# A change to a kernel

A Trainium2 kernel in raw Bass. Each change is traced through the code before it is run; then its result is given, and at the end why.

## The inputs

From the reference program:

~~~python
D_MODEL = 2048
BATCH = 1
SEQ = 512
DEPTH = 1
GMLP_CHUNK = 128
GMLP_GROUPS = 4
GMLP_GROUP_DIM = 128
GMLP_WIDTH = GMLP_GROUPS * GMLP_GROUP_DIM
DN_HEADS = 8
DN_HEAD_DIM = 128
DN_WIDTH = DN_HEADS * DN_HEAD_DIM
DN_CONV = 4
DN_CHUNK = 64
XA_HEADS = 4
XA_HEAD_DIM = 128
XA_WIDTH = XA_HEADS * XA_HEAD_DIM
N_MEM = 256
MIX_WIDTH = GMLP_WIDTH + DN_WIDTH + XA_WIDTH
EPS = 1e-6
SEG_WIDTHS = (GMLP_WIDTH, GMLP_WIDTH, GMLP_WIDTH,
              DN_WIDTH, DN_WIDTH, DN_WIDTH, DN_WIDTH, DN_HEADS, DN_HEADS,
              XA_WIDTH, XA_WIDTH)
IN_WIDTH = sum(SEG_WIDTHS)
SPLIT_POINTS = tuple(sum(SEG_WIDTHS[:i + 1]) for i in range(len(SEG_WIDTHS) - 1))
CHUNK = 64
Q_BLOCK = 128
HEAD_DIM = 128
D_MIX = D_MODEL
D_SB = D_MIX // 2
D_CH = D_MIX - D_SB
N_HEADS_SB = D_SB // HEAD_DIM
N_HEADS_CH = D_CH // HEAD_DIM
LEFT_CHUNKS = 8
BAND = LEFT_CHUNKS + 1
REL_CLIP = 256
N_REL = REL_CLIP + CHUNK
D_IN = 4 * D_SB + 4 * D_CH
NORM_EPS = 1e-6
NEG_BIG = -1e30
def setup_inputs(seed=0):
    out = dict(first_inputs(seed))
    for name, value in second_inputs(seed + 1).items():
        if name != "x":
            out[name + "_2"] = value
    return out
def setup_inputs(seed=0):
    import zlib
    import numpy as np
    out = dict(_drawn_inputs(seed))
    spreads = {}
    factors = {'gmlp_ln_g': 4.169,
     'gmlp_ln_b': 3.996,
     'gmlp_bs': 3.055,
     'mem_norm_g': 8.0,
     'norm_g_2': 6.546,
     'q_norm_g_2': 8.0,
     'k_norm_g_2': 8.0,
     'rel_bias_2': 8.0}
    for name, (base, spread) in spreads.items():
        noise = np.random.default_rng([zlib.crc32(name.encode()), seed]).standard_normal(out[name].shape)
        drawn = base * np.exp(spread * noise) if base else spread * noise
        out[name] = __import__('jax').numpy.asarray(drawn.astype(out[name].dtype))
    for name, factor in factors.items():
        out[name] = (out[name] * factor).astype(out[name].dtype)
    return out
~~~

## The kernel

This version passes the check below. Parts that the changes do not touch are left out, as marked.

~~~python
from contextlib import ExitStack
import numpy as np
import concourse.bass as bass
from concourse import mybir
P = 128
S = 512
D = 2048
KT = D // P
NB = S // P
EPS = 1e-6
SCALE = float(P) ** -0.5
NEG = -1e30
GM, DN, XA, MEM = 4, 8, 4, 256
# ... lines 14 to 19 left out
U_DN = U_X + 2 * XA
U_ZU = U_DN + 4 * DN
U_O1 = U_ZU + 2 * GM
U_D2 = U_O1 + KT
U_O2 = U_D2 + 8 * DN
U_END = U_O2 + KT
# ... lines 26 to 33 left out
C_LN, C_MEM, C_FIN, C_LN2 = 0, KT, 2 * KT, 3 * KT
# ... lines 35 to 39 left out
C_ALL = C_EVEN + LEVELS
# ... lines 41 to 47 left out
        self.eng, self.sem, self.base, self.n = eng, sem, 0, 0
# ... lines 49 to 58 left out
def build(nc, w, w_ab, xT, memT, rows_in, consts, negatives, params, ws_t, bs_b, ln_rows, rel, x1_dram, rows_dram, outT):
    with ExitStack() as ctx:
# ... lines 61 to 65 left out
        raw = [sb(f"raw{i}", [P, KT * P]) for i in range(2)]
        w_hi = [sb(f"w_hi{i}", [P, KT * P], F32R) for i in range(2)]
        w_lo = [sb(f"w_lo{i}", [P, KT * P], F32R) for i in range(2)]
# ... lines 69 to 78 left out
        par = sb("par", [P, C_ALL])
# ... lines 80 to 86 left out
        pb = [ctx.enter_context(nc.psum_tensor(f"pb{i}", [P, S], F32)) for i in range(6)]
# ... lines 88 to 90 left out
        Y, E, SS, SQ = tl(0), tl(1), tl(2), tl(3)
# ... lines 92 to 108 left out
        LB, SPB, WB = (scratch[:, i * S:i * S + NB * (NB + 1) // 2 * P] for i in (9, 12, 15))
# ... lines 110 to 117 left out
        MEMRAW, XR = tl(4, 8), tl(15)
# ... lines 119 to 136 left out
        AB = 2 * DN
        def pair(a, two):
            return a.rearrange("p (r two t) -> p r two t", two=2, t=P)[:, :, two, :]
        def turned(a):
            return pair(a, 1)[:, :, ::-1]
# ... lines 142 to 148 left out
        def bits(base, k):
            return par[:, base + k:base + k + 1]
# ... lines 151 to 155 left out
        def v3(a):
            return a.rearrange("p (c t) -> p c t", t=P)
        UP = [0, 512, 896, 1152]
        UN = [S - P * b for b in range(NB)]
# ... lines 160 to 169 stand in the diff
            dn_y dn_sig dn_s dn_sq dn_sl dn_ss dn_r dn_n
            rows_t rows_out rows_in eg kb dec_in dec_e kk at ai tp kbg m_lvl y_ps yt u_ps u_sb w_ps xy
            ks_ps vd vn_ps vn o_ps s_ps st o_sq o_sl o_ss o_r qg
# ... lines 173 to 179 stand in the diff
        @block.sync
        def _(sp):
            def load(u, slot):
                sp.dma_start(raw[slot][:, :], w[u]).then_inc(sem[f"w_in{slot}"], 16)
            def piece(u, f, n=1):
                c = slice(f * S, (f + n) * S)
                return sp.dma_start(raw[u][:, c], w[u][:, c])
            def mem(k, n, done):
                m = slice(k * MEM, (k + n) * MEM)
                sp.dma_start(MEMRAW[:, m], memT[:, m]).then_inc(sem[done], 16)
            piece(0, 0).then_inc(sem["early_in0"], 16)
            mem(0, 2, "par_in")
            mem(2, 2, "mem_in1")
            for f in (1, 2, 3):
                piece(0, f).then_inc(sem[f"early_in{f}"], 16)
            piece(1, 0).then_inc(sem["next_in"], 16)
            mem(4, 4, "mem_in2")
            piece(1, 1, 3).then_inc(sem["w_in1"], 16)
            mem(8, 4, "mem_in3")
            for u in (2, 3):
                sp.wait_ge(sem["hi"], 4 * (u - 1))
                sp.wait_ge(sem["lo"], 4 * (u - 1))
# ... lines 202 to 212 stand in the diff
        @block.gpsimd
        def _(pool):
            def rows(h):
                for j, row in enumerate((GROW, BROW)):
# ... lines 217 to 221 left out
            def x_rows(i):
                if i >= 2:
                    pool.wait_ge(sem["row_sq"], i - 1)
# ... lines 225 to 229 left out
            pool.dma_start(WAB, w_ab).then_inc(sem["wab_in"], 16)
# ... lines 231 to 249 left out
            for j in range(2):
                for q in range(NB):
                    t = slice(q * 32, (q + 1) * 32)
# ... lines 253 to 256 left out
            def head(h, last=False):
                pool.wait_ge(sem["at"], h + 1)
                for k in range(LEVELS):
                    if k >= 2:
                        pool.wait_ge(sem["xy"], LEVELS * h + k - 1)
                    nc.gpsimd.tensor_tensor(v3(blk(ML, NB * (k % 2), 2)), pair(AT, 0),
                                            C[f"level{k}"].rearrange("p (c t) -> p c t", c=1).broadcast_to([P, 2, P]),
# ... lines 264 to 270 left out
            with pool.Fori(0, DN - 1) as h:
# ... lines 272 to 277 left out
            with pool.Fori(0, KT // 2 - 1) as i:
# ... lines 279 to 286 left out
            pool.dma_start(BIAS, rel[0]).then_inc(sem["b_bias"], 16)
            with pool.Fori(1, DN) as h:
                pool.wait_ge(sem["b_add"], NB * h)
                pool.dma_start(BIAS, rel[h]).then_inc(sem["b_bias"], 16)
# ... lines 291 to 298 stand in the diff
            pool.wait_ge(sem["evac"], U_O2 + KT - 1)
            pool.dma_start(outT[KT - 2], blk(OUTS, 0, NB)).then_inc(sem["o2_st0"], 16)
            for s in range(2):
                pool.wait_ge(sem[f"o2_st{s}"], 8 * KT - 16 * s)
        @block.scalar
        def _(act):
            st = Steps(act, sem["act_steps"])
            A = nc.scalar.activation
            def hi(u, slot, mid=None):
                act.wait_ge(sem[f"w_in{slot}"], 8 * u + 8 * slot)
                act.wait_ge(sem["unit"], u - 1)
                for q in range(4):
                    c = slice(q * S, (q + 1) * S)
                    A(w_hi[slot][:, c], raw[slot][:, c], ACT.Copy).then_inc(sem["hi"], 1)
                    if mid and q == 0:
                        mid()
            def sigmoid(ready, n, done):
                act.wait_ge(sem[ready], n)
                st.then(A(E, SS, ACT.Exp, scale=-1.0))
                st.then(A(E, E, ACT.Ln, bias=1.0))
                A(E, E, ACT.Exp, scale=-1.0).then_inc(sem[done], 1)
# ... lines 320 to 322 left out
            def rsqrt(dst, src, scale, ready, n, done):
                act.wait_ge(sem[ready], n)
                st.then(A(dst, src, ACT.Ln, bias=eps[:, 0:1], scale=scale))
                A(dst, dst, ACT.Exp, scale=-0.5).then_inc(sem[done], 1)
            def operand_hi(k, n=S):
                t = bass.ds(k * n, n) if not isinstance(k, int) else slice(k * n, (k + 1) * n)
                A(act_hi[:, t], big[:, t], ACT.Copy).then_inc(sem["act_hi"], 1)
            act.preload_act_table_set("natural_log_exp_and_others")
            act.dma_start(par[:, :], params).then_inc(sem["par_in"], 16)
            act.wait_ge(sem["init"], 1)
            def piece(u, f):
                c = slice(f * S, (f + 1) * S)
                A(w_hi[u][:, c], raw[u][:, c], ACT.Copy).then_inc(sem["hi"], 1)
            def mem_hi(k0, n, done, at=16):
                act.wait_ge(sem[done], at)
                for k in range(k0, k0 + n):
                    A(memory(k)[:, 0:MEM], MEMRAW[:, k * MEM:(k + 1) * MEM], ACT.Copy,
                      scale=par[:, C_MEM + k:C_MEM + k + 1]).then_inc(sem["act_hi"], 1)
# ... lines 341 to 343 left out
            mem_hi(2, 2, "mem_in1")
# ... lines 345 to 347 left out
            act.wait_ge(sem["next_in"], 16)
            piece(1, 0)
            mem_hi(4, 4, "mem_in2")
# ... lines 351 to 353 left out
            hi(2, 0, lambda: mem_hi(8, 4, "mem_in3"))
            def row_squares(i):
                t = ROW_ORDER[i]
                act.wait_ge(sem[f"slot_in{i % 2}"], 16 * (i // 2) + 16)
                A(ROWS[i % 2], ROWS[i % 2], ACT.Square, accum_out=RCOL[:, t:t + 1]).then_inc(sem["row_sq"], 1)
            def row_scales(t0, t1, n):
                act.wait_ge(sem["row_sq"], n)
                r = RCOL[:, t0:t1]
                st.then(A(r, r, ACT.Ln, bias=eps[:, 0:1], scale=1.0 / D))
                st.then(A(r, r, ACT.Exp, scale=-0.5))
                for t in range(t0, t1):
                    ins = A(blk(DIAG, t), C["ident"], ACT.Copy, scale=RCOL[:, t:t + 1])
                ins.then_inc(sem["diag"], 1)
            def x_hi(i0, i1):
                for i in range(i0, i1):
# ... lines 369 to 371 left out
                    A(act_hi[:, k * S:(k + 1) * S], big[:, k * S:(k + 1) * S], ACT.Copy,
                      scale=par[:, C_LN + k:C_LN + k + 1]).then_inc(sem["act_hi"], 1)
            hi(3, 1, lambda: mem_hi(12, 4, "mem_in4"))
            hi(4, 0)
            x_hi(0, 2)
            hi(5, 1)
            x_hi(2, 4)
            hi(6, 0)
            row_squares(0)
            hi(7, 1)
            x_hi(4, 6)
            hi(U_V, 0)
            row_squares(1)
            x_hi(6, 8)
            hi(U_V + 1, 1)
# ... lines 387 to 391 left out
            hi(U_V + 2, 0)
            x_hi(12, KT)
            act.wait_ge(sem["x_ps"], 1)
            A(XR, pb[1][:, :], ACT.Copy).then_inc(sem["x_r"], 1)
            act.wait_ge(sem["consts_in"], 64)
            A(sums[:, :], SUMS_IN, ACT.Copy)
            for i in range(XT, MT + XT):
# ... lines 399 to 405 stand in the diff
            A(gate["beta"][:, :], gate["beta"][:, :], ACT.Exp, scale=-1.0).then_inc(sem["ab_act"], 1)
            hi(U_X, U_X % 2)
            act.wait_ge(sem["ab_gc"], 1)
            A(gate["egl"][:, :], gate["a"][:, :], ACT.Exp)
            A(gate["ekd"][:, :], gate["t"][:, :], ACT.Exp).then_inc(sem["ab_e"], 1)
            def gelu(u, n):
# ... lines 412 to 414 left out
                st.then(A(E, SQ, ACT.Exp, scale=-GELU_SLOPE))
                st.then(A(E, E, ACT.Ln, bias=1.0))
                A(E, E, ACT.Exp, scale=-1.0).then_inc(sem["ge_sig"], 1)
            def v_in(c):
# ... lines 419 to 422 left out
                A(blk(GV, NB * c, NB), chunk_bank[c][:, :], ACT.Copy, scale=RCOL[:, MT + c:MT + c + 1]).then_inc(sem["evac"], 1)
# ... lines 424 to 426 left out
            def v_sig(c):
                e = blk(VTOK, NB * c, NB)
                act.wait_ge(sem["ge_t"], c + 1)
                st.then(A(e, e, ACT.Exp, scale=-GELU_SLOPE))
                st.then(A(e, e, ACT.Ln, bias=1.0))
                A(e, e, ACT.Exp, scale=-1.0).then_inc(sem["ge_sig"], 1)
            def v_var(c):
# ... lines 434 to 436 left out
                st.then(A(r, r, ACT.Ln, bias=eps[:, 0:1], scale=1.0 / (GM * P)))
                A(r, r, ACT.Exp, scale=-0.5).then_inc(sem["ln_r"], 1)
# ... lines 439 to 445 left out
            hi(U_X + 1, (U_X + 1) % 2)
# ... lines 447 to 449 left out
            with act.Fori(0, XA) as i:
                st.enter(i, 2)
                hi(2 * i + U_X + 2, U_X % 2)
                for b in range(2):
                    act.wait_ge(sem["x_max"], 2 * i + b + 1)
                    for c in (2 * b, 2 * b + 1):
                        m = slice((c % 2) * MEM, (c % 2 + 1) * MEM)
# ... lines 457 to 460 left out
                A(v3(MVH), head_values(i), ACT.Copy).then_inc(sem["x_pt"], 1)
                for b in range(2):
                    act.wait_ge(sem["x_tp"], 2 * i + b + 1)
                    A(XPH[:, b * S:(b + 1) * S], pb[2 + b][:, :], ACT.Copy).then_inc(sem["x_pt"], 1)
# ... lines 465 to 474 left out
            def level(h, k):
# ... lines 476 to 479 left out
                if k < LEVELS - 1:
                    A(UI[:, 0:P], pb[2][:, 0:P], ACT.Copy).then_inc(sem["u_sb"], 1)
                else:
                    A(UI[:, 0:P], pb[2][:, 0:P], ACT.Copy, scale=bits(C_ODD, k))
                    A(UI[:, P:2 * P], pb[2][:, 0:P], ACT.Copy, scale=bits(C_EVEN, k)).then_inc(sem["u_sb"], 1)
            def new_value(h, c):
                act.wait_ge(sem["vn_ps"], NB * h + c + 1)
                A(VN, pb[1][:, 0:P], ACT.Copy).then_inc(sem["vn"], 1)
# ... lines 488 to 575 left out
            A(E, E, ACT.Exp, scale=-1.0).then_inc(sem["ge_sig"], 1)
# ... lines 577 to 579 left out
            def o1_squares(k):
# ... lines 581 to 586 left out
                A(SS, x1, ACT.Square, scale=par[:, at(k + C_FIN)]).then_inc(sem["o1_sq"], 1)
# ... lines 588 to 593 left out
            def x1_hi(k):
                t = slice(k * S, (k + 1) * S)
                A(act_hi[:, t], big[:, t], ACT.Copy, scale=g2[:, k:k + 1]).then_inc(sem["act_hi"], 1)
# ... lines 597 to 609 left out
            def d2_head(h, last=False):
# ... lines 611 to 613 left out
                for j in range(3):
                    next_hi(j)
                    if j < 2:
                        act.wait_ge(sem["evac"], u + (j + 1))
                        A([QH, KH][j], [QA, KA][j], ACT.Copy).then_inc(sem["a_hi"], 1)
                for i, c in enumerate(reversed(range(NB))):
# ... lines 620 to 622 left out
                    st.then(A(lb, lb, ACT.Exp, scale=-1.0))
# ... lines 624 to 630 left out
                for b in range(NB):
                    act.wait_ge(sem["a_tp"], NB * h + b + 1)
                    A(WBH[:, UP[b]:UP[b] + UN[b]], pb[b][:, 0:UN[b]], ACT.Copy).then_inc(sem["a_wh"], 1)
                for j in range(2):
# ... lines 635 to 640 left out
                    A([QH, KH][j], [QB, KBN][j], ACT.Copy).then_inc(sem["b_hi"], 1)
# ... lines 642 to 647 left out
                A(VTH, pb[4][:, :], ACT.Copy).then_inc(sem["b_vh"], 1)
# ... lines 649 to 652 left out
                for b in range(NB):
                    act.wait_ge(sem["b_tp"], NB * h + b + 1)
                    A(PTH[:, UP[b]:UP[b] + UN[b]], pb[b][:, 0:UN[b]], ACT.Copy).then_inc(sem["b_pt"], 1)
# ... lines 656 to 662 left out
                if last:
                    act.wait_ge(sem["unit"], U_O2)
# ... lines 665 to 667 left out
            with act.Fori(0, DN - 1) as h:
# ... lines 669 to 671 left out
            d2_head(DN - 1, True)
            act.wait_ge(sem["mixed"], M1 + 2 * DN)
            operand_hi(KT - 1)
            with act.Fori(0, KT // 2 - 1) as i:
# ... lines 676 to 681 stand in the diff
            V = nc.vector
            def lo(u, slot, quarters=range(4)):
                for q in quarters:
                    dve.wait_ge(sem["hi"], 4 * u + (q + 1))
                    c = slice(q * S, (q + 1) * S)
                    V.tensor_tensor(w_lo[slot][:, c], raw[slot][:, c], w_hi[slot][:, c].bitcast(F32), ALU.subtract)\
                        .then_inc(sem["lo"], 1)
            def unit(u):
                dve.wait_ge(sem["unit"], u + 1)
            def operand_lo(k, before):
                t = bass.ds(k * S, S) if not isinstance(k, int) else slice(k * S, (k + 1) * S)
                dve.wait_ge(sem["act_hi"], k + (before + 1))
                V.tensor_tensor(act_lo[:, t], big[:, t], act_hi[:, t].bitcast(F32), ALU.subtract).then_inc(sem["act_lo"], 1)
            def chunks(mask):
                return mask.rearrange("p (c t) -> p c t", c=1).broadcast_to([P, NB, P])
            V.memset(eps[:, :], EPS).then_inc(sem["init"], 1)
            V.memset(WARM, 0.0).then_inc(sem["init"], 1)
            for u in range(4):
                lo(u, u % 2, (0,))
                for k in range(4 * u, 4 * u + 4):
                    dve.wait_ge(sem["act_hi"], k + 1)
                    V.scalar_tensor_tensor(memory(k)[:, MEM:S], MEMRAW[:, k * MEM:(k + 1) * MEM],
                                           par[:, C_MEM + k:C_MEM + k + 1], memory(k)[:, 0:MEM].bitcast(F32),
                                           ALU.mult, ALU.subtract).then_inc(sem["act_lo"], 1)
                lo(u, u % 2, (1, 2, 3))
            V.tensor_tensor(g2[:, :], par[:, C_FIN:C_FIN + KT], par[:, C_LN2:C_LN2 + KT], ALU.mult)
            def x_low(i):
                k = X_ORDER[i]
                t = slice(k * S, (k + 1) * S)
                dve.wait_ge(sem["act_hi"], KT + i + 1)
                V.scalar_tensor_tensor(act_lo[:, t], big[:, t], par[:, C_LN + k:C_LN + k + 1], act_hi[:, t].bitcast(F32),
                                       ALU.mult, ALU.subtract).then_inc(sem["act_lo"], 1)
            def mem_out(quad):
                for f in range(4):
                    if f < 3:
                        dve.wait_ge(sem["m_ps"], 3 * quad + f + 1)
# ... lines 718 to 721 left out
                    V.tensor_reduce(dst, mem_bank[4 * quad + f][:, :].rearrange("p (h m) -> p m h", m=MEM), AX, ALU.add)\
                        .then_inc(sem["evac"], 1)
            lo(4, 0)
# ... lines 725 to 731 stand in the diff
            lo(6, 0)
            x_low(2)
            x_low(3)
            lo(7, 1)
            x_low(4)
            x_low(5)
            lo(U_V, 0)
            mem_out(1)
            lo(U_V + 1, 1)
            for i in range(6, 12):
                x_low(i)
            lo(U_V + 2, 0)
            for i in range(12, KT):
                x_low(i)
# ... lines 746 to 752 stand in the diff
            bias8 = par[:, C_DT:C_DT + DN].rearrange("p (c h) -> p c h", c=1).broadcast_to([P, NB, DN])
            both = Y[:, 0:NB * 2 * DN].rearrange("p (c f) -> p c f", f=AB)
            st.then(V.tensor_reduce(both, pb[0][:, :].rearrange("p (c x f) -> p c f x", c=NB, f=32)[:, :, 0:AB, :], AX, ALU.add))
# ... lines 756 to 767 stand in the diff
            dve.wait_ge(sem["ab_cum"], 1)
            n = NB * DN
            V.tensor_copy(gate["gc"][:, :], pb[0][:, 0:n])
            st.then(V.tensor_copy(gate["a"][:, :], pb[0][:, n:2 * n]))
            V.tensor_tensor(gate["t"][:, :], gate["a"][:, :], gate["gc"][:, :], ALU.subtract).then_inc(sem["ab_gc"], 1)
            dve.wait_ge(sem["ab_e"], 1)
            for j, name in enumerate(("gc", "beta")):
                V.transpose(gate_rows[:, j * 32:(j + 1) * 32], gate[name][:, :]).then_inc(sem["rows_t"], 1)
            def gelu(u, slot, n, dst, mid=None):
                unit(u)
                V.tensor_tensor(Y, bank[slot][:, :], XR, ALU.mult).then_inc(sem["evac"], 1)
                dve.wait_ge(sem["ge_sq"], n)
                st.then(V.tensor_scalar(SQ, SQ, GELU_CUBE, 1.0, ALU.mult, ALU.add))
# ... lines 781 to 786 left out
            def silu(u, slot, ready, done, n, dst):
                unit(u)
                V.tensor_tensor(dst, bank[slot][:, :], XR, ALU.mult).then_inc(sem["evac"], 1)
                dve.wait_ge(sem["evac"], u + 1)
                V.tensor_scalar(SS, dst, SILU_FLOOR, None, ALU.max).then_inc(sem[ready], 1)
                dve.wait_ge(sem[done], n)
                st.then(V.tensor_tensor(dst, dst, E, ALU.mult))
            def v_poly(c):
                y, t = blk(GV, NB * c, NB), blk(VTOK, NB * c, NB)
                dve.wait_ge(sem["ge_sq"], c + 1)
                st.then(V.tensor_scalar(t, t, GELU_CUBE, 1.0, ALU.mult, ALU.add))
                st.then(V.tensor_tensor(t, t, y, ALU.mult))
                V.tensor_scalar(t, t, SILU_FLOOR / GELU_SLOPE, None, ALU.max).then_inc(sem["ge_t"], 1)
            def v_mean(c):
# ... lines 801 to 803 left out
                st.then(V.tensor_reduce(mean, y, AX, ALU.add))
                V.tensor_scalar(mean, mean, -1.0 / (GM * P), None, ALU.mult).then_inc(sem["ln_s"], 1)
            def v_norm(c):
                y = blk(GV, NB * c, NB)
                dve.wait_ge(sem["ln_r"], c + 1)
                st.then(V.scalar_tensor_tensor(y, y, stat[:, c:c + 1], LNG, ALU.add, ALU.mult))
                V.scalar_tensor_tensor(blk(VTOK, NB * c, NB), y, stat[:, NB + c:NB + c + 1], LNB, ALU.mult, ALU.add)\
                    .then_inc(sem["ln_v"], 1)
            dve.wait_ge(sem["x_ps"], 3)
            V.tensor_tensor(MK.rearrange("p (h m) -> p h m", m=MEM), MK.rearrange("p (h m) -> p h m", m=MEM),
                            bank[0][:, 0:MEM].rearrange("p (h m) -> p h m", h=1).broadcast_to([P, XA, MEM]), ALU.mult)
# ... lines 815 to 818 left out
            lo(U_X, U_X % 2)
# ... lines 820 to 827 left out
            with dve.Fori(0, XA) as i:
# ... lines 829 to 831 left out
                V.scalar_tensor_tensor(CQ, bank[U_X % 2][:, :], SCALE, XR, ALU.mult, ALU.mult).then_inc(sem["evac"], 1)
# ... lines 833 to 861 left out
            def conv(h, j, tensor):
                u0 = U_DN + j
# ... lines 864 to 867 left out
                V.tensor_tensor(SS, bank[u0 % 2][:, :], XR, ALU.mult).then_inc(sem["evac"], 1)
# ... lines 869 to 874 left out
                V.tensor_scalar(SS, Y, SILU_FLOOR, None, ALU.max).then_inc(sem["dn_y"], 1)
            def q_or_k(h, j, p=None, mid=None):
# ... lines 877 to 881 left out
                V.tensor_tensor(SS, Y, E, ALU.mult).then_inc(sem["dn_s"], 1)
# ... lines 883 to 895 left out
                scale = SCALE if j == 0 else 1.0
# ... lines 897 to 899 left out
            def z_of_head(h, p=None):
                u0 = U_DN + 2
# ... lines 902 to 904 left out
                V.tensor_tensor(Y, bank[u0 % 2][:, :], XR, ALU.mult).then_inc(sem["evac"], 1)
                dve.wait_ge(sem["evac"], u + 1)
                V.tensor_scalar(SS, Y, SILU_FLOOR, None, ALU.max).then_inc(sem["dn_y"], 1)
# ... lines 908 to 921 left out
                V.tensor_tensor(pair(AT, 0), pair(AT, 0), pair(AT, 1), ALU.add).then_inc(sem["at"], 1)
# ... lines 923 to 930 left out
            def v_of_head(h, p=None):
# ... lines 932 to 936 left out
                V.tensor_tensor(pair(VT, 1), turned(Y), turned(E), ALU.mult).then_inc(sem["dn_n"], 1)
# ... lines 938 to 945 left out
            def z_unit(g, between=None):
                u0 = U_ZU
                u = 2 * g + u0
                unit(u)
                V.tensor_tensor(GZ, bank[u0 % 2][:, :], XR, ALU.mult).then_inc(sem["evac"], 1)
                dve.wait_ge(sem["evac"], u + 1)
                V.tensor_scalar(SS, GZ, SILU_FLOOR, None, ALU.max).then_inc(sem["z_y"], 1)
# ... lines 953 to 958 left out
            def u_unit(g, mid=None):
                u0 = U_ZU + 1
# ... lines 961 to 987 left out
            def level(h, k):
# ... lines 989 to 1001 left out
                if k < LEVELS - 1:
                    V.tensor_tensor(packed(XIE, k + 1), blocks(k + 1, 1, 0), blocks(k + 1, 0, 1), ALU.add).then_inc(sem["xy"], 1)
# ... lines 1004 to 1011 left out
            def recurrence(h, lo_part, keys=None):
                for c in range(NB):
# ... lines 1014 to 1025 left out
                    else:
                        V.scalar_tensor_tensor(ST, ST, gate["egl"][:, bass.ds(h + DN * c, 1)], pb[3][:, 0:P],
                                               ALU.mult, ALU.add).then_inc(sem["st"], 1)
# ... lines 1029 to 1032 left out
            def head_out(h):
# ... lines 1034 to 1037 left out
                V.tensor_tensor(pair(out, 1), turned(OSQ), pair(SZ, 1), ALU.mult).then_inc(sem["mixed"], 1)
# ... lines 1039 to 1084 left out
            def x1_tile(i, j):
                u0 = U_O1 + j
# ... lines 1087 to 1090 left out
                V.tensor_tensor(x1, bank[u0 % 2][:, :], blk(XIN, NB * j, NB), ALU.add).then_inc(sem["evac"], 1)
            def x1_sums(n):
# ... lines 1093 to 1095 left out
                V.tensor_tensor(ACC2, ACC2, SS, ALU.add).then_inc(sem["o1_acc"], 1)
# ... lines 1097 to 1124 left out
            def d2_head(h, last=False):
                u = 8 * h + U_D2
                def slot(j):
# ... lines 1128 to 1130 left out
                def gate_in(j, dst):
                    unit(u + j)
                    V.tensor_tensor(dst, bank[slot(j)][:, :], R12, ALU.mult).then_inc(sem["evac"], 1)
                    dve.wait_ge(sem["evac"], u + (j + 1))
                    V.tensor_scalar(SS, dst, SILU_FLOOR, None, ALU.max).then_inc(sem["g_y"], 1)
# ... lines 1136 to 1149 left out
                for i, c in enumerate(reversed(range(NB))):
# ... lines 1151 to 1155 left out
                    sp = SPB[:, t][:, ::-1]
                    st.then(V.tensor_tensor_scan(LB[:, t][:, ::-1], sp, sp, 0.0, ALU.add, ALU.max))
                    st.then(V.tensor_tensor(WB[:, t], pb[c][:, 0:DNN[c]], LB[:, t], ALU.subtract))
                    V.scalar_tensor_tensor(WB[:, own], WB[:, own], 0.0, C["hide"], ALU.min, ALU.add).then_inc(sem["a_x"], 1)
# ... lines 1160 to 1166 left out
                for j in range(2):
                    unit(u + 4 + j)
                    V.tensor_tensor(Y, bank[slot(4 + j)][:, :], R12, ALU.mult).then_inc(sem["evac"], 1)
# ... lines 1170 to 1182 left out
                    else:
                        V.scalar_tensor_tensor(KBN, Y, par[:, C_KG:C_KG + 1], E, ALU.mult, ALU.mult).then_inc(sem["b_n"], 1)
# ... lines 1185 to 1189 left out
                for c in range(NB):
                    pc = PB[:, DO[c]:DO[c] + DNN[c]]
                    dve.wait_ge(sem["b_sc"], NB * h + c + 1)
                    V.tensor_tensor(pc, pb[c][:, 0:DNN[c]], BIAS[:, S - DNN[c]:S], ALU.add).then_inc(sem["b_add"], 1)
# ... lines 1194 to 1196 left out
                V.tensor_tensor(VBT, bank[slot(6)][:, :], R12, ALU.mult).then_inc(sem["evac"], 1)
# ... lines 1198 to 1208 left out
                for b in range(NB):
                    t = slice(UP[b], UP[b] + UN[b])
# ... lines 1211 to 1225 left out
                if last:
                    for k in range(12, KT - 1):
                        operand_lo(k, 4 * KT)
                    lo(U_O2 + 1, (U_O2 + 1) % 2, (0, 1))
                    operand_lo(KT - 1, 4 * KT)
                    lo(U_O2 + 1, (U_O2 + 1) % 2, (2, 3))
                else:
                    next_lo(7)
            with dve.Fori(0, DN - 1) as h:
                st.enter(h, 1 + 4 * NB + 1 + 1 + NB + 2 + 2)
# ... lines 1236 to 1246 stand in the diff
                    .then_inc(sem["o2_xf"], 1)
                dve.wait_ge(sem["o2_xf"], n)
                unit(2 * i + u0)
                V.tensor_tensor(blk(OUTS, NB * j, NB), bank[u0 % 2][:, :], X2, ALU.add)\
                    .then_inc(sem["evac"], 1)
            for j in range(2):
                out_tile(0, j)
            with dve.Fori(1, KT // 2 - 1) as i:
                for j in range(2):
                    dve.wait_ge(sem[f"o2_st{j}"], 16 * i)
# ... lines 1257 to 1263 stand in the diff
                return nc.tensor.matmul(out, a, b, start=start, stop=stop, skip_group_check=skip)
            def tp(out, a):
                return nc.tensor.transpose(out, a, C["ident"])
            def mm3(out, a, b, i, cols):
# ... lines 1268 to 1281 stand in the diff
                    ah, al = act_hi[:, k * S:(k + 1) * S], act_lo[:, k * S:(k + 1) * S]
                    wh, wl = w_hi[slot][:, k * P:(k + 1) * P], w_lo[slot][:, k * P:(k + 1) * P]
                    mm(out, wh, ah, k == 0, False)
                    mm(out, wh, al, False, False)
                    ins = mm(out, wl, ah, False, k == KT - 1)
                    if free and k in (3, 7, 11):
                        ins.then_inc(sem["tiles"], 1)
                if k1 == KT:
                    ins.then_inc(sem["unit"], 1)
            def mem_block(u):
                quad, q = divmod(u, 4)
                slot = u % 2
                for f in range(4):
                    out = mem_bank[4 * quad + f]
                    pe.wait_ge(sem["hi"], 4 * u + f + 1)
                    pe.wait_ge(sem["lo"], 4 * u + f + 1)
                    for k in range(4 * q, 4 * q + 4):
# ... lines 1299 to 1301 left out
                        c = slice(f * S + (k - 4 * q) * P, f * S + (k - 4 * q + 1) * P)
                        mm(out[:, :], w_hi[slot][:, c], m[:, :], k == 0, False)
                        ins = mm(out[:, MEM:2 * MEM], w_lo[slot][:, c], m[:, 0:MEM], False, k == KT - 1)
                    if q == 3 and f < 3:
                        ins.then_inc(sem["m_ps"], 1)
                ins.then_inc(sem["unit"], 1)
            pe.wait_ge(sem["init"], 2)
# ... lines 1309 to 1312 left out
            def v_gemm(j, quarters, chunks=range(NB)):
                u = U_V + j
                slot = u % 2
                for q in quarters:
                    pe.wait_ge(sem["hi"], 4 * u + q + 1)
                    pe.wait_ge(sem["lo"], 4 * u + q + 1)
                    pe.wait_ge(sem["act_hi"], KT + 4 * j + q + 1)
                    pe.wait_ge(sem["act_lo"], KT + 4 * j + q + 1)
                    f = slice(q * S, (q + 1) * S)
                    for c in chunks:
                        t = slice(X_ORDER[4 * j + q] * S + c * P, X_ORDER[4 * j + q] * S + (c + 1) * P)
                        out = chunk_bank[c][:, :]
                        mm(out, act_hi[:, t], w_hi[slot][:, f], j == 0 and q == 0, False)
                        mm(out, act_hi[:, t], w_lo[slot][:, f], False, False)
# ... lines 1327 to 1333 stand in the diff
                    for j in range(4):
                        k = 4 * g + j
                        ins = mm(pb[0][32 * j:32 * j + AB, :], WAB[:, k * AB:(k + 1) * AB],
                                 big[:, k * S:(k + 1) * S], g == 0, g == KT // 4 - 1)
                ins.then_inc(sem["ab_mm"], 1)
# ... lines 1339 to 1346 left out
            pe.wait_ge(sem["diag"], 1)
            mm(pb[1][:, :], C["ones"], DIAG[:, MT * P:(MT + XT) * P]).then_inc(sem["x_ps"], 1)
            ab_gemm()
            v_gemm(2, [0, 1])
            pe.wait_ge(sem["x_r"], 1)
# ... lines 1352 to 1365 stand in the diff
                   gate["g"][:, :].rearrange("p (r two h) -> p r two h", two=2, h=DN)[:, :, two, :])
            mm(pb[0][:, n:2 * n], C["ones"], gate["g"][:, :]).then_inc(sem["ab_cum"], 1)
            for c in range(NB):
                ins = v_gemm(GM - 1, range(4), [c])
                ins.then_inc(sem["v_ps" if c < NB - 1 else "unit"], 1)
            pe.wait_ge(sem["sp_w"], 1)
            with pe.Fori(0, XA) as i:
                u = 2 * i + U_X
                z = (U_X + 1) % 2
                gemm(u, U_X % 2)
                gemm(u + 1, z, 0, 4)
# ... lines 1377 to 1381 left out
                gemm(u + 1, z, 4, 10)
# ... lines 1383 to 1387 left out
                gemm(u + 1, z, 10, KT)
                pe.wait_ge(sem["x_ptl"], 2 * i + 2)
                for b in range(2):
                    t = slice(b * S, (b + 1) * S)
# ... lines 1392 to 1399 left out
            def dn_gemm(h, j, k0, k1):
                gemm(4 * h + (U_DN + j), (U_DN + j) % 2, k0, k1)
# ... lines 1402 to 1540 left out
            def projection(u0, before, pairs, free):
                for j in range(2):
                    gemm(u0 + j, (u0 + j) % 2, before=before if j == 0 else None)
                with pe.Fori(1, pairs - 1) as i:
                    for j in range(2):
                        gemm(2 * i + (u0 + j), (u0 + j) % 2)
                for j in range(2):
                    u = u0 + 2 * pairs - 2 + j
                    gemm(u, u % 2, free=free and j == 1)
# ... lines 1550 to 1615 left out
                pe.wait_ge(sem["b_vtok"], h + 1)
                pe.wait_ge(sem["b_ptl"], NB * h + NB)
                values(PTH, PTL).then_inc(sem["b_o"], 1)
            with pe.Fori(0, DN - 1) as h:
# ... lines 1620 to 1626 stand in the diff
    odd = np.arange(P)[:, None] >> np.arange(LEVELS)[None, :] & 1
    return -odd.astype(np.float32), odd.astype(np.float32) - 1
def constants():
    j, i = np.meshgrid(np.arange(P), np.arange(P), indexing="ij")
# ... lines 1631 to 1635 left out
def kernel(**inputs):
# ... lines 1637 to 1656 left out
    assert w.shape[0] == U_END
# ... lines 1658 to 1660 left out
    params = np.concatenate([
        cols(f["ln_g"][0]), cols(f["mem_norm_g"][0]), cols(f["final_g"]), cols(f["norm_g_2"][0]),
        conv, cols(f["dn_norm_g"][0]), cols(f["q_norm_g_2"][0]),
        cols(f["k_norm_g_2"][0]), np.broadcast_to(f["dn_a_log"][0], (P, DN)), np.broadcast_to(f["dn_dt_bias"][0], (P, DN)), *row_bits()],
# ... lines 1665 to 1667 left out
    arrays = {
# ... lines 1669 to 1677 left out
        "bs_b": np.broadcast_to(f["gmlp_bs"][0].reshape(1, GM * P), (P, GM * P)),
        "ln_rows": np.broadcast_to(np.concatenate([f["gmlp_ln_g"][0], f["gmlp_ln_b"][0]])[None, :], (P, 2 * gm)),
# ... lines 1680 to 1690 left out
~~~

## The check

Each version is built for the chip and then run in the instruction-level simulator with its race detector on. The run must end, and the outputs must be finite and agree with the reference within bounds. A version can fail by a data race, a semaphore race, a deadlock, NaN or inf, wrong values, a read of memory that it has not written, or a refusal by the build. The simulator fills memory that was never written with NaN and refuses most reads of bytes that still belong to an earlier tile. The race detector takes semaphore waits and drains, with what follows from them, as order. Queue order serves between TensorE's matmuls and transposes, except in the row-tile case below; on another engine it does not order a compute instruction's write after an earlier compute instruction's read, whatever the distance. It also counts as data races, when nothing orders them, two engines on one PSUM bank and 32-partition quadrant, reads included; two matmuls from different row tiles of one tiling mode into one bank and quadrant; and two Pool instructions in which different Q7 cores both read or both write the same 16 partitions, the cores being counted from each operand's start partition. A wait on an engine's compute instruction covers its earlier compute instructions. Most reads of SBUF or PSUM bytes last written under another tensor's name are refused, padding included.

## Change 1, to the kernel above

~~~diff
--- before.py
+++ after.py
@@ -160,10 +160,10 @@
         DO = [0, 128, 384, 768]
         DNN = [P * (b + 1) for b in range(NB)]
         names = """consts_in cst_in par_in tile_in0 tile_in1 tile_in2 tile_in3 early_in0 early_in1 early_in2 early_in3 w_in0 w_in1 hi lo unit evac act_hi act_lo tiles
-            mem_in1 mem_in2 mem_in3 mem_in4 next_in m_ps wab_in wab ab_mm ab_sb row_sq diag x_ps x_r
+            mem_in1 mem_in2 mem_in3 mem_in4 next_in m_ps wab_in ab_dve ab_mm row_sq diag x_ps x_r
             mixed
             dve_steps act_steps
-            ab_ps ab_exp ab_act ab_g ab_cum ab_e ab_gc
+            ab_ps ab_act ab_cum ab_e ab_gc
             ge_sq ge_t ge_sig z_y z_sig
             v_ps ln_s ln_r ln_v sp_w sp_o gated
             x_sc x_max x_exp x_p x_tp x_pt x_ptl x_o xz_y xz_sig
@@ -173,7 +173,7 @@
             slot_in0 slot_in1 o1_sq o1_acc o1_st o1_ss o1_r1 o1_t o1_r2 o1_r12
             a_vps a_vtok a_hi a_lo a_z a_l a_x a_w a_tp a_wh a_wl a_o
             g_y g_sig b_sq b_sql b_hi b_lo b_ss b_r b_n b_vps b_vh b_vtok b_bias b_sc b_add b_max b_exp b_p b_tp b_pt b_ptl b_o
-            o2_x0 o2_x1 o2_xf o2_st0 o2_st1 init""".split()
+            o2_x0 o2_x1 o2_xf o2_st0 o2_st1 init rest0 rest1 neg""".split()
         sem = {n: ctx.enter_context(nc.semaphore(n)) for n in names}
         gate_v = {n: t[:, :].rearrange("p (c h) -> p c h", h=DN) for n, t in gate.items()}
         block = ctx.enter_context(nc.Block())
@@ -202,11 +202,15 @@
                 load(u, u % 2)
                 if u == 2:
                     mem(12, 4, "mem_in4")
-            with sp.Fori(1, U_END // 2 - 1) as i:
+            with sp.Fori(1, U_O2 // 2 + 1) as i:
                 for slot in range(2):
                     sp.wait_ge(sem["hi"], 8 * i + 4 * slot + 4)
                     sp.wait_ge(sem["lo"], 8 * i + 4 * slot + 4)
                     load(2 * i + 2 + slot, slot)
+            for u in range(U_O2 + 4, U_END):
+                sp.wait_ge(sem["hi"], 4 * (u - 1))
+                sp.wait_ge(sem["neg"], 4 * (u - 3 - U_O2))
+                load(u, u % 2)
             sp.wait_ge(sem["evac"], U_O2 + KT)
             sp.dma_start(outT[KT - 1], blk(OUTS, NB, NB)).then_inc(sem["par_in"], 16)
             sp.wait_ge(sem["par_in"], 48)
@@ -291,8 +295,10 @@
             pool.wait_ge(sem["mixed"], M1 + 2 * DN)
             for s in range(2):
                 pool.dma_start(blk(XIN, NB * s, NB), x1_dram[s]).then_inc(sem[f"o2_x{s}"], 16)
-            with pool.Fori(0, KT // 2 - 1) as i:
+            for i in range(KT // 2 - 1):
                 for s in range(2):
+                    pool.wait_ge(sem["neg"], 4 * (2 * i + s + 1))
+                    pool.dma_start(w_lo[s][:, :], w[2 * i + (U_O2 + s + 2)], accum_op=ALU.add).then_inc(sem[f"rest{s}"], 16)
                     pool.wait_ge(sem["evac"], 2 * i + (U_O2 + s + 1))
                     pool.dma_start(outT[2 * i + s], blk(OUTS, NB * s, NB)).then_inc(sem[f"o2_st{s}"], 16)
                     pool.dma_start(blk(XIN, NB * s, NB), x1_dram[2 * i + s + 2]).then_inc(sem[f"o2_x{s}"], 16)
@@ -399,7 +405,7 @@
                 row_squares(i)
             row_scales(0, MT, MT + XT)
             hi(U_V + 3, 1)
-            act.wait_ge(sem["ab_exp"], 1)
+            act.wait_ge(sem["ab_dve"], 3)
             st.then(A(gate["t"][:, :], gate["t"][:, :], ACT.Exp, scale=-1.0))
             A(gate["t"][:, :], gate["t"][:, :], ACT.Ln, bias=1.0).then_inc(sem["ab_act"], 1)
             A(small[:, 0:DN], par[:, C_ALOG:C_ALOG + DN], ACT.Exp).then_inc(sem["ab_act"], 1)
@@ -676,6 +682,9 @@
                 for j in range(2):
                     u0 = U_O2 + j
                     hi(2 * i + u0 + 2, u0 % 2)
+                    for q in range(4):
+                        c = slice(q * S, (q + 1) * S)
+                        A(w_lo[j][:, c], raw[j][:, c], ACT.Copy, scale=-1.0).then_inc(sem["neg"], 1)
         @block.vector
         def _(dve):
             st = Steps(dve, sem["dve_steps"])
@@ -725,7 +734,7 @@
             mem_out(0)
             dve.wait_ge(sem["wab_in"], 16)
             ab = WAB.rearrange("p (k j) -> p k j", j=AB)
-            V.tensor_tensor(ab, ab, par[:, C_LN:C_LN + KT].rearrange("p (k j) -> p k j", j=1).broadcast_to([P, KT, AB]), ALU.mult)                .then_inc(sem["wab"], 1)
+            V.tensor_tensor(ab, ab, par[:, C_LN:C_LN + KT].rearrange("p (k j) -> p k j", j=1).broadcast_to([P, KT, AB]), ALU.mult)                .then_inc(sem["ab_dve"], 1)
             lo(5, 1)
             x_low(0)
             x_low(1)
@@ -746,7 +755,7 @@
             dve.wait_ge(sem["ab_mm"], 1)
             dve.wait_ge(sem["x_r"], 1)
             V.tensor_tensor(pair(SS, 0), pair(pb[0][:, :], 0), pair(XR, 0), ALU.mult)
-            V.tensor_tensor(pair(SS, 1), turned(pb[0][:, :]), turned(XR), ALU.mult).then_inc(sem["ab_sb"], 1)
+            V.tensor_tensor(pair(SS, 1), turned(pb[0][:, :]), turned(XR), ALU.mult).then_inc(sem["ab_dve"], 1)
             lo(U_V + 3, 1)
             dve.wait_ge(sem["ab_ps"], 1)
             gv = gate_v
@@ -756,12 +765,12 @@
             V.tensor_scalar(gv["beta"], both[:, :, DN:2 * DN], SILU_FLOOR, None, ALU.max)
             st.then(V.tensor_tensor(gv["a"], both[:, :, 0:DN], bias8, ALU.add))
             st.then(V.tensor_scalar(gv["g"], gv["a"], -1.0, None, ALU.mult))
-            V.tensor_tensor(gv["t"], gv["a"], gv["g"], ALU.max).then_inc(sem["ab_exp"], 1)
+            V.tensor_tensor(gv["t"], gv["a"], gv["g"], ALU.max).then_inc(sem["ab_dve"], 1)
             dve.wait_ge(sem["ab_act"], 1)
             st.then(V.scalar_tensor_tensor(gate["a"][:, :], gate["a"][:, :], 0.0, gate["t"][:, :], ALU.max, ALU.add))
             dve.wait_ge(sem["ab_act"], 2)
             a8 = small[:, 0:DN].rearrange("p (c h) -> p c h", c=1).broadcast_to([P, NB, DN])
-            V.scalar_tensor_tensor(gv["g"], gv["a"], -1.0, a8, ALU.mult, ALU.mult).then_inc(sem["ab_g"], 1)
+            V.scalar_tensor_tensor(gv["g"], gv["a"], -1.0, a8, ALU.mult, ALU.mult).then_inc(sem["ab_dve"], 1)
             dve.wait_ge(sem["ab_act"], 3)
             st.then(V.tensor_scalar(gate["beta"][:, :], gate["beta"][:, :], 1.0, None, ALU.add))
             st.then(V.reciprocal(gate["beta"][:, :], gate["beta"][:, :]))
@@ -1236,11 +1245,9 @@
                 d2_head(h)
                 st.leave(DN - 1)
             d2_head(DN - 1, True)
-            def out_tile(i, j, more=True):
+            def out_tile(i, j):
                 u0 = U_O2 + j
                 n = 2 * i + j + 1
-                if more:
-                    lo(2 * i + u0 + 2, u0 % 2)
                 dve.wait_ge(sem[f"o2_x{j}"], 16 * i + 16)
                 dve.wait_ge(sem["evac"], 2 * i + u0)
                 V.scalar_tensor_tensor(X2, blk(XIN, NB * j, NB), par[:, bass.ds(2 * i + j + C_FIN, 1)], R1, ALU.mult, ALU.mult)\
@@ -1257,7 +1264,7 @@
                     out_tile(i, j)
             for j in range(2):
                 dve.wait_ge(sem[f"o2_st{j}"], 16 * (KT // 2 - 1))
-                out_tile(KT // 2 - 1, j, False)
+                out_tile(KT // 2 - 1, j)
         @block.tensor
         def _(pe):
             def mm(out, a, b, start=True, stop=True, skip=False):
@@ -1268,14 +1275,15 @@
                 mm(out, blk(a[0], i), b[0][:, cols], True, False)
                 mm(out, blk(a[0], i), b[1][:, cols], False, False)
                 return mm(out, blk(a[1], i), b[0][:, cols], False, True)
-            def gemm(u, slot, k0=0, k1=KT, before=None, free=False):
+            def gemm(u, slot, k0=0, k1=KT, before=None, free=False, low=True):
                 out = bank[slot][:, :]
                 if k0 == 0:
                     pe.wait_ge(sem["evac"], u - 1)
                 for k in range(k0, k1):
                     if k % 4 == 0:
                         pe.wait_ge(sem["hi"], 4 * u + (k // 4 + 1))
-                        pe.wait_ge(sem["lo"], 4 * u + (k // 4 + 1))
+                        if low:
+                            pe.wait_ge(sem["lo"], 4 * u + (k // 4 + 1))
                     if before is not None:
                         pe.wait_ge(sem["act_hi"], before + k + 1)
                         pe.wait_ge(sem["act_lo"], before + k + 1)
@@ -1327,7 +1335,7 @@
                         ins = mm(out, act_lo[:, t], w_hi[slot][:, f], False, j == GM - 1 and q == 3)
                 return ins
             def ab_gemm():
-                pe.wait_ge(sem["wab"], 1)
+                pe.wait_ge(sem["ab_dve"], 1)
                 pe.wait_ge(sem["evac"], 6)
                 for g in range(KT // 4):
                     pe.wait_ge(sem[f"tile_in{g}"], 16)
@@ -1352,14 +1360,14 @@
             for n in range(XA):
                 ins = tp(pb[1][:, n * P:(n + 1) * P], MVF[:, n * MEM + P:(n + 1) * MEM])
             ins.then_inc(sem["x_ps"], 1)
-            pe.wait_ge(sem["ab_sb"], 1)
+            pe.wait_ge(sem["ab_dve"], 2)
             for c in range(NB):
                 ins = tp(pb[0][:, c * P:(c + 1) * P], blk(SS, c))
             ins.then_inc(sem["ab_ps"], 1)
             pe.wait_ge(sem["diag"], 2)
             mm(bank[0][:, 0:MEM], C["ones"], DIAG[:, 0:MT * P]).then_inc(sem["x_ps"], 1)
             v_gemm(2, [2, 3]).then_inc(sem["unit"], 1)
-            pe.wait_ge(sem["ab_g"], 1)
+            pe.wait_ge(sem["ab_dve"], 4)
             n = NB * DN
             for two, upto in ((0, C["tri_from"]), (1, C["tri_to"])):
                 mm(pb[0][:, 0:n].rearrange("p (r two h) -> p r two h", two=2, h=DN)[:, :, two, :], upto,
@@ -1620,7 +1628,12 @@
                 d2_head(h)
                 gemm(8 * h + (U_D2 + 8), U_D2 % 2)
             d2_head(DN - 1)
-            projection(U_O2, 4 * KT, KT // 2, False)
+            for j in range(2):
+                gemm(U_O2 + j, j, before=4 * KT if j == 0 else None)
+            with pe.Fori(1, KT // 2) as i:
+                for j in range(2):
+                    pe.wait_ge(sem[f"rest{j}"], 16 * i)
+                    gemm(2 * i + (U_O2 + j), j, low=False)
 def negatives():
     return np.concatenate([-np.tril(np.ones((P, P), np.float32)), -np.ones((P, P), np.float32)], axis=1)
 def row_bits():
~~~

### Trace

1. The hunks, in order.
- Names: `wab`, `ab_sb`, `ab_exp`, `ab_g` go; `ab_dve` comes. `rest0`, `rest1`, `neg` come. Four out, four in.
- SP: the load loop ends at `U_O2 // 2 + 1`; later loads wait on `neg` instead of `lo`.
- Pool: the output loop is unrolled and gains an accumulating DMA into `w_lo[s]` from `w`.
- ACT: waits `ab_dve` 3; the last loop writes `-raw[j]` into `w_lo[j]`, four quarters, `neg` +1 each.
- DVE: four increments renamed to `ab_dve`; `out_tile` loses its `lo`.
- PE: `gemm` gains `low`; three `ab` waits renamed; the last projection is written out with `rest{j}` waits.

2. Unit numbers. The calls `hi(7, 1)`, `hi(U_V, 0)` give U_V = 8, with four v units and then `U_X`, so U_X = 12. U_DN = 12+8 = 20, U_ZU = 52, U_O1 = 60, U_D2 = 76, U_O2 = 140, U_END = 156. U_O2 is even, so using `j` as slot in `gemm(..., j, ...)`, `w_lo[j]`, `raw[j]` agrees with `u0 % 2` in `hi` and `out_tile`.

3. `ab_dve`. Increments in DVE program order: WAB product (1), the second SS product (2), `gv["t"]` (3), the `gv["g"]` product (4). PE waits 1 for WAB, 2 for SS, 4 for g; ACT waits 3 for t. Can two different increments meet one wait? All four come from one engine. The Trainium skill describes the VectorE queue as strict FIFO, and a wait on an instruction covers earlier ones, so value n always means the nth. Does DVE hang before 4? Between 3 and 4 it waits `ab_act` 1 and 2, which ACT gives after `ab_dve` 3. Closed.

4. SP loads. `Fori(1, 71)` loads units 4..143. At i = 70, slot 1: `hi` and `lo` at least 568 = 4*142, then load 143. DVE still produces `lo` for units 0..141: the last printed are `lo(U_O2 + 1, ...)` (0,1) and (2,3). Total 568, so the wait is met.
Unit 144: `hi` 572 (through unit 142), `neg` 4*(144-143) = 4, unit 142's four. Unit 149: `neg` 24, units 142..147. Unit 155: `hi` 616, `neg` 48, units 142..153. Each load waits for both readers of the unit two before it in the same `raw` slot. DVE no longer reads `raw` for these units. The loads number 16*71 = 1136 on `w_in0` at unit 142, equal to `8 * u`. Closed.

5. ACT. The loop has i = 0..6, j = 0,1: units 142..155, `neg` total 56. `hi(142)` waits `unit` at least 141, so gemm 140 has read `w_hi[0]` and `w_lo[0]`. The negation follows that wait, and `raw[0]` was waited for by `w_in0`. Is the prior DMA write of `w_lo[0]` ordered before the negation of unit 144? `hi(144)` waits `unit` 143; gemm 142 itself waited `rest0` 16. Ordered.
Is the DVE write `lo(140)` ordered? gemm 140 waited `lo`, and the ACT wait follows it. The operands are SBUF to SBUF with an immediate scale, legal for ACT.

6. Arithmetic. `w_hi` is the F32R rounding of raw. `w_lo` gets the F32R rounding of -raw, its exact negative if rounding is symmetric. The DMA adds `w[u]`, giving raw - hi, which `lo` used to compute. Pool index: `2*i + 142 + s`, at i=0,s=0 unit 142; i=3,s=1 unit 149; i=6,s=1 unit 155, in bounds.
Is it the right DMA kind? The Trainium skill puts accumulation and casts on the GpSimd path only, and says a float32r destination always casts; this one is issued from Pool. How the cast and the add combine is not stated by the Trainium skill. If the source were rounded before the add, the low part would become zero. This cannot be excluded from the code and stays as risk.

7. Accumulate against other accesses of `w_lo[s]`. Pool waits `neg` 4*(2i+s+1): i=0,s=0 is 4; i=3,s=1 is 32; i=6,s=1 is 56, the final total. So the ACT write has completed for all quarters. No other accumulate into that slot is in flight: the previous one was waited for by PE before its gemm, and ACT waited for that gemm. The skill's warning on accumulates, that the earlier access must be waited for, is met. Each destination element is named once. `rest0` and `rest1` are separate and each has one DMA in flight.

8. PE. Units 140 and 141 use `low=True` and the `before=4*KT` wait on 140 only, as `projection` did. `Fori(1, 8)`: i=1 waits `rest{j}` 16, i=4 waits 64, i=7 waits 112; each sem gets 7*16 = 112. Units 142..155 are covered. `hi` waits per quarter remain. PSUM: `evac` at least u-1 means unit u-2 was read from the bank before overwriting. Closed.

9. Deadlock by hand. Pool (0,0): `neg` 4 needs gemm 140, which needs nothing from this loop. It issues rest0, then waits `evac` 141, from `out_tile(0,0)`, needing o2_x0, already issued. Pool (0,1): `neg` 8 needs gemm 141; issues rest1 before waiting `evac` 142. gemm 142 needs rest0 and `evac` 141; gemm 143 needs rest1 and `evac` 142. Pool (1,0): `neg` 12 needs `unit` 143 and load 144, which needs `neg` 4. Middle (3,0): `neg` 28 is unit 148, needing gemm 146 and its rest0 64, issued... that number needs correction in step 10. Last (6,1): `neg` 56 needs gemm 153.

10. Correction: unit 146 is i=3 in the PE loop, so it waits rest0 48, issued by Pool trip 2, two slots before trip 3. No cycle.

11. DVE after losing `lo`. Did its `hi` wait order anything else? The first write to X2 used to follow `hi(142)`, hence gemm 140. Now it follows `o2_x0` and `evac` 140. ACT's work before that point is covered by DVE's `operand_lo(KT - 1)` wait on `act_hi`, ACT's last instruction before its loop. PE's attention reads end at `b_o`; the DVE line consuming that and X2's placement are left out, so nothing is concluded from them. gemm 140 and 141 read only `act_hi`, `act_lo`, `w_hi`, `w_lo`. OUTS writes follow `unit(...)`. X2 reuse is closed by `dve.wait_ge(sem["evac"], 2 * i + u0)`, and XIN reuse by Pool's `evac` wait.

12. Weighing. Counts meet at first, middle and last trips, and no wait is left without an increment. The riskiest new access is the accumulating DMA into F32R `w_lo[s]`, closed before by `pool.wait_ge(sem["neg"], 4 * (2 * i + s + 1))` and after by `pe.wait_ge(sem[f"rest{j}"], 16 * i)`. What remains is how accumulation into float32r is built and rounded, with H or F the alternatives. The forecast is a pass.

Verdict before the run: it passes the check (chance of passing: 76 in 100).

### Result

The version passed the check.

## Why change 1 passed

A near version failed with a semaphore race:

~~~text
SemaphoreRace: Activation (I-1630) increments semaphore 114:lo from 568 to 569 and is not ordered after SP (I-7957)'s wait for it >= 568, which can be met by DVE (I-3744) (incremented it to 567), DVE (I-3746) (incremented it to 568) and also by DVE (I-3744) (incremented it to 567) and this update: on hardware the wait may pass after either.
~~~

From that version to this one (the hunks that bear on the fault; 3 others are left out):

~~~diff
--- before.py
+++ after.py
@@ -174,5 +174,5 @@
             a_vps a_vtok a_hi a_lo a_z a_l a_x a_w a_tp a_wh a_wl a_o
             g_y g_sig b_sq b_sql b_hi b_lo b_ss b_r b_n b_vps b_vh b_vtok b_bias b_sc b_add b_max b_exp b_p b_tp b_pt b_ptl b_o
-            o2_x0 o2_x1 o2_xf o2_st0 o2_st1 init rest0 rest1""".split()
+            o2_x0 o2_x1 o2_xf o2_st0 o2_st1 init rest0 rest1 neg""".split()
         sem = {n: ctx.enter_context(nc.semaphore(n)) for n in names}
         gate_v = {n: t[:, :].rearrange("p (c h) -> p c h", h=DN) for n, t in gate.items()}
@@ -203,9 +203,13 @@
                 if u == 2:
                     mem(12, 4, "mem_in4")
-            with sp.Fori(1, U_END // 2 - 1) as i:
+            with sp.Fori(1, U_O2 // 2 + 1) as i:
                 for slot in range(2):
                     sp.wait_ge(sem["hi"], 8 * i + 4 * slot + 4)
                     sp.wait_ge(sem["lo"], 8 * i + 4 * slot + 4)
                     load(2 * i + 2 + slot, slot)
+            for u in range(U_O2 + 4, U_END):
+                sp.wait_ge(sem["hi"], 4 * (u - 1))
+                sp.wait_ge(sem["neg"], 4 * (u - 3 - U_O2))
+                load(u, u % 2)
             sp.wait_ge(sem["evac"], U_O2 + KT)
             sp.dma_start(outT[KT - 1], blk(OUTS, NB, NB)).then_inc(sem["par_in"], 16)
@@ -294,5 +298,5 @@
             for i in range(KT // 2 - 1):
                 for s in range(2):
-                    pool.wait_ge(sem["lo"], 4 * (2 * i + U_O2 + s + 3))
+                    pool.wait_ge(sem["neg"], 4 * (2 * i + s + 1))
                     pool.dma_start(w_lo[s][:, :], w[2 * i + (U_O2 + s + 2)], accum_op=ALU.add).then_inc(sem[f"rest{s}"], 16)
                     pool.wait_ge(sem["evac"], 2 * i + (U_O2 + s + 1))
@@ -681,5 +685,5 @@
                     for q in range(4):
                         c = slice(q * S, (q + 1) * S)
-                        A(w_lo[j][:, c], raw[j][:, c], ACT.Copy, scale=-1.0).then_inc(sem["lo"], 1)
+                        A(w_lo[j][:, c], raw[j][:, c], ACT.Copy, scale=-1.0).then_inc(sem["neg"], 1)
         @block.vector
         def _(dve):
@@ -1272,5 +1276,5 @@
                 mm(out, blk(a[0], i), b[1][:, cols], False, False)
                 return mm(out, blk(a[1], i), b[0][:, cols], False, True)
-            def gemm(u, slot, k0=0, k1=KT, before=None, free=False):
+            def gemm(u, slot, k0=0, k1=KT, before=None, free=False, low=True):
                 out = bank[slot][:, :]
                 if k0 == 0:
@@ -1279,5 +1283,6 @@
                     if k % 4 == 0:
                         pe.wait_ge(sem["hi"], 4 * u + (k // 4 + 1))
-                        pe.wait_ge(sem["lo"], 4 * u + (k // 4 + 1))
+                        if low:
+                            pe.wait_ge(sem["lo"], 4 * u + (k // 4 + 1))
                     if before is not None:
                         pe.wait_ge(sem["act_hi"], before + k + 1)
@@ -1629,5 +1634,5 @@
                 for j in range(2):
                     pe.wait_ge(sem[f"rest{j}"], 16 * i)
-                    gemm(2 * i + (U_O2 + j), j)
+                    gemm(2 * i + (U_O2 + j), j, low=False)
 def negatives():
     return np.concatenate([-np.tril(np.ones((P, P), np.float32)), -np.ones((P, P), np.float32)], axis=1)
~~~

The place most likely to break is the handover from DVE's subtraction to ACT's negation of the low part. `lo` now has increments from DVE only and stops at 4*142 = 568. ACT counts units 142 to 155 on its own `neg`, 14*4 = 56.

In the near version ACT's negation ended in `.then_inc(sem["lo"], 1)`. Its first one follows `hi(142)`, which waits `unit` 141. That proves gemm 140 done, hence `lo` at 564, but says nothing of quarters (2, 3) of `lo(U_O2 + 1, ...)`. DVE could stand at 567 while ACT added one. SP's wait for 568, at i = 70, slot 1 (8*70 + 4 + 4), would then pass before DVE's last read of `raw[1]`, and `load(143, 1)` would overwrite it. The message names this pair: SP's wait met by DVE's 567 and 568, or by 567 and the Activation update.

Here `.then_inc(sem["neg"], 1)`, the SP loop cut at `U_O2 // 2 + 1`, the `neg` waits on SP and Pool, and `low=False` leave `lo` and `neg` with one incrementing engine each. The rule, that a wait must not be met by different unordered increments, comes from the check and the message. The accumulate itself is fenced by `neg` before and `rest{j}` after.

The trace in hindsight. Steps 4, 7 and 8 decided it: the `neg` and `rest` waits order each `raw` reload from unit 144 on and each accumulate. Step 3 asked whether different increments could meet one wait, but only for `ab_dve`. Step 4 counted `lo` to 568 from DVE without asking this, so the reason for `neg` was not named. Step 9's "its rest0 64" is false: unit 146 is i = 3, so 16*3 = 48, as step 10 corrected. Step 6's doubt about the cast and add into float32r is settled for the simulator only; on the chip it is not run. Step 11 left X2's placement open, its lines being left out; the pass shows no race there in the simulator.

To carry over. When a second engine takes over producing a buffer that another engine counted on a shared semaphore, check at the handover count whether the new engine's first increment is ordered after the old engine's last one or after the wait for that count; if neither, a wait at that count can pass early, and a separate semaphore for the new engine keeps it exact.
